# A change to a kernel

A Trainium2 kernel in raw Bass. Each change is traced through the code before it is run; then its result is given, and at the end why.

## The inputs

From the reference program:

~~~python
D_MODEL = 1024
BATCH = 1
SEQ = 256
DEPTH = 2
MEM_LEN = 256
EPS = 1e-6
SB_HEADS = 8
SB_HEAD_DIM = 64
SB_WIDTH = SB_HEADS * SB_HEAD_DIM
SB_BLOCK = 128
GLA_HEADS = 4
GLA_DK = 64
GLA_DV = 128
GLA_KW = GLA_HEADS * GLA_DK
GLA_VW = GLA_HEADS * GLA_DV
GLA_GATE_RANK = 16
GLA_GATE_TAU = 16.0
GLA_CHUNK = 64
CA_HEADS = 4
CA_HEAD_DIM = 128
CA_WIDTH = CA_HEADS * CA_HEAD_DIM
N_BRANCH = 3
IN_SPLITS = (SB_WIDTH, SB_WIDTH, SB_WIDTH, GLA_KW, GLA_KW, GLA_VW, GLA_GATE_RANK, GLA_VW, CA_WIDTH, N_BRANCH * D_MODEL)
IN_WIDTH = 3 * SB_WIDTH + 2 * GLA_KW + 2 * GLA_VW + GLA_GATE_RANK + CA_WIDTH + N_BRANCH * D_MODEL
D_FF = 2816
N_EXPERTS = 8
TOP_K = 2
D_FF_EXPERT = 3584
N_DENSE = (DEPTH + 1) // 2
N_MOE = DEPTH // 2
kernel_name = 'hybrid_sb_gla_memxattn_moe_trunk'
_drawn_inputs = setup_inputs
def setup_inputs(seed: int = 0) -> dict:
    key = jax.random.key(seed)
    ks = jax.random.split(key, 24)
    f32 = jnp.float32
    L = DEPTH
    def nrm(k, shape, fan_in):
        return jax.random.normal(k, shape, f32) * (fan_in ** -0.5)
    def gain(k, shape):
        return 1.0 + 0.1 * jax.random.normal(k, shape, f32)
    return {
        'x': jax.random.normal(ks[0], (BATCH, SEQ, D_MODEL), f32),
        'mem': jax.random.normal(ks[1], (BATCH, MEM_LEN, D_MODEL), f32),
        'mix_norm_g': gain(ks[2], (L, D_MODEL)),
        'w_in': nrm(ks[3], (L, D_MODEL, IN_WIDTH), D_MODEL),
        'sb_q_g': gain(ks[4], (L, SB_HEAD_DIM)),
        'sb_k_g': gain(ks[5], (L, SB_HEAD_DIM)),
        'gla_a_up': nrm(ks[6], (L, GLA_GATE_RANK, GLA_KW), GLA_GATE_RANK),
        'gla_a_b': 0.1 * jax.random.normal(ks[7], (L, GLA_KW), f32),
        'gla_o_g': gain(ks[8], (L, GLA_DV)),
        'ca_q_g': gain(ks[9], (L, CA_HEAD_DIM)),
        'ca_k_g': gain(ks[10], (L, CA_HEAD_DIM)),
        'mem_norm_g': gain(ks[11], (L, D_MODEL)),
        'w_mem_kv': nrm(ks[12], (L, D_MODEL, 2 * CA_WIDTH), D_MODEL),
        'w_br_sb': nrm(ks[13], (L, SB_WIDTH, D_MODEL), SB_WIDTH),
        'w_br_gla': nrm(ks[14], (L, GLA_VW, D_MODEL), GLA_VW),
        'w_br_ca': nrm(ks[15], (L, CA_WIDTH, D_MODEL), CA_WIDTH),
        'w_out': nrm(ks[16], (L, D_MODEL, D_MODEL), D_MODEL),
        'ffn_norm_g': gain(ks[17], (L, D_MODEL)),
        'ff_w_gate_up': nrm(ks[18], (N_DENSE, D_MODEL, 2 * D_FF), D_MODEL),
        'ff_w_down': nrm(ks[19], (N_DENSE, D_FF, D_MODEL), D_FF),
        'moe_w_router': nrm(ks[20], (N_MOE, D_MODEL, N_EXPERTS), D_MODEL),
        'moe_w_gate_up': nrm(ks[21], (N_MOE, N_EXPERTS, D_MODEL, 2 * D_FF_EXPERT), D_MODEL),
        'moe_w_down': nrm(ks[22], (N_MOE, N_EXPERTS, D_FF_EXPERT, D_MODEL), D_FF_EXPERT),
    }
def setup_inputs(seed=0):
    import zlib
    import numpy as np
    out = dict(_drawn_inputs(seed))
    spreads = {}
    factors = {'ca_q_g': 2.844}
    for name, (base, spread) in spreads.items():
        noise = np.random.default_rng([zlib.crc32(name.encode()), seed]).standard_normal(out[name].shape)
        drawn = base * np.exp(spread * noise) if base else spread * noise
        out[name] = __import__('jax').numpy.asarray(drawn.astype(out[name].dtype))
    for name, factor in factors.items():
        out[name] = (out[name] * factor).astype(out[name].dtype)
    return out
~~~

## The kernel

This version passes the check below. Parts that the changes do not touch are left out, as marked.

~~~python
from contextlib import ExitStack
import concourse.bass as bass
from concourse import mybir
F32 = mybir.dt.float32
F32R = mybir.dt.float32r
I32 = mybir.dt.int32
U32 = mybir.dt.uint32
ALU = mybir.AluOpType
ACT = mybir.ActivationFunctionType
AX = mybir.AxisListType
P = 128
SEQ, DM, MEM = 256, 1024, 256
NT = SEQ // P
KT = DM // P
LAYERS = 2
EPS = 1e-6
BW = 512
SB_HEADS, SB_DH = 8, 64
GLA_HEADS, GLA_DK, GLA_DV, GLA_CHUNK, GATE_RANK, GATE_TAU = 4, 64, 128, 64, 16, 16.0
CA_HEADS, CA_DH = 4, 128
BRANCHES = 3
D_FF, EXPERTS, D_EXP = 2816, 8, 3584
# ... lines 23 to 28 left out
RAW, SPLIT = 5, 5
# ... lines 30 to 33 left out
EXP_RAW, LOAD = 21, 3
# ... lines 35 to 39 left out
FF_BLOCKS = [(c, min(BW, D_FF - c)) for c in range(0, D_FF, BW)]
FF_PARTS = [FF_BLOCKS[:3], FF_BLOCKS[3:]]
# ... lines 42 to 49 left out
LANE, LANES = 32, 4
OUT = DM // LANES
# ... lines 52 to 56 left out
def column(n):
    return slice(n, n + 1) if type(n) is int else bass.ds(n, 1)
def is_first(i):
    return type(i) is int and i == 0
WIDE_BLOCKS, FEW_BLOCKS = 3, 2
CAP, FEW = WIDE_BLOCKS * LANE, FEW_BLOCKS * LANE
BLOCKS_AT = (3, 2, 3, 2, 3, 3, 2)
# ... lines 64 to 66 left out
SLOTS = EXPERTS + OVER
# ... lines 68 to 73 left out
        self.slabs, self.width, self.banks, self.taker = slabs, width, banks, taker
# ... lines 75 to 85 left out
def product_table(w_in, w_mem_kv, w_br, w_out, ff_gu, ff_down):
    table = []
    def add(name, layer, kind, lhs, slabs, width, banks, taker):
# ... lines 89 to 91 left out
        p.before = [q for q in table if q.banks & banks][-3:]
# ... lines 93 to 96 left out
    turn = [0]
    def cols(name, layer, w, c, width, lhs, taker, pair=None):
# ... lines 99 to 108 left out
    def rows(name, layer, w, r, n, lhs, banks):
# ... lines 110 to 132 left out
def trunk(nc, x_in, mem_in, mix_norm_g, w_in, sb_q_g, sb_k_g, gla_a_up, gla_a_b, gla_o_g, ca_q_g,
# ... lines 134 to 138 left out
    PRE = len(flat)
# ... lines 140 to 142 left out
    with ExitStack() as ctx:
        def sb(name, shape, dt=F32):
            return ctx.enter_context(nc.sbuf_tensor(name, shape, dt))
        def sem(name):
            return ctx.enter_context(nc.semaphore(name))
        xs = sb("xs", [P, NT, DM])
# ... lines 149 to 153 left out
        nms, nrstd = sb("nms", [P, NT]), sb("nrstd", [P, NT])
        mem_rstd = sb("mem_rstd", [P, NT])
        ident = sb("ident", [P, P])
        neg_tri = sb("neg_tri", [P, P])
        neg_one = sb("neg_one", [P, P])
        rev_tri = sb("rev_tri", [P, P])
# ... lines 160 to 165 stand in the diff
                return trunk_only.enter_context(nc.sbuf_tensor(name, shape, dt))
            qT = early("qT", [P, 4, SEQ])
            kT = early("kT", [P, 4, SEQ])
# ... lines 169 to 178 left out
            gates = early("gates", [P, NT, DM])
# ... lines 180 to 189 left out
        exp_raw = sb("exp_raw", [P, EXP_RAW, EXP_SLAB])
        yf = sb("yf", [P, 2, WIDE_BLOCKS * OUT], F32R)
        hs = sb("hs", [P, WIDE_BLOCKS * STEP[0][1] // LANES])
        xf = sb("xf", [P, WIDE_BLOCKS * OUT])
        hf = sb("hf", [P, 2, WIDE_BLOCKS * STEP[0][1] // LANES])
        sel = sb("sel", [P, NT, CAP])
# ... lines 196 to 226 left out
        iota_c = rev_tri
# ... lines 228 to 233 left out
        E = EXPERTS
# ... lines 235 to 241 left out
        count, key, rank, cap, few = (sm(240 + 8 * i, E) for i in range(5))
# ... lines 243 to 245 left out
        slot_pos, slot_comb = sm(400, NT, SLOTS + 1), sm(432, NT, SLOTS + 1)
        before, excess, start_at = sm(464, E), sm(472, E), sm(480, E)
# ... lines 248 to 250 left out
        pa = ctx.enter_context(nc.psum_tensor("pa", [P, 4 * BW], F32))
        ps = ctx.enter_context(nc.psum_tensor("ps", [P, 4 * BW], F32))
        raw_ready = [sem(f"raw_ready{i}") for i in range(RAW)]
        hi_ready, lo_ready, slab_used = sem("hi_ready"), sem("lo_ready"), sem("slab_used")
        taken = {"act": sem("act_took"), "dve": sem("dve_took"), "rows": sem("tile_took")}
# ... lines 256 to 261 left out
        consts = sem("consts")
        norm_sq, norm_ms, norm_rs, norm_done = (sem(f"norm_{n}") for n in ("sq", "ms", "rs", "done"))
        turn_ready, turn_hi, turn_lo = sem("turn_ready"), sem("turn_hi"), sem("turn_lo")
        head_ms, head_rs, head_scaled, head_done = (sem(f"head_{n}") for n in (
            "ms", "rs", "scaled", "done"))
        sb_sp, sb_uu, sb_um, sb_min, sb_exp, sb_wm, sb_hi, sb_tri, sb_u_hi, sb_u_lo = (
            sem(f"sb_{n}") for n in ("softplus", "u", "u_masked", "arg", "weight", "weight_masked",
                                     "hi", "tri", "u_hi", "u_lo"))
        gla_lg, gla_la, gla_exp, gla_dec, gla_sc, gla_zero, gla_mask, gla_state, \
            gla_o, gla_scaled, gla_hi = (sem(f"gla_{n}") for n in (
                "lg", "la", "exp", "dec", "scores", "zero", "masked", "states", "o",
                "scaled", "hi"))
        ca_max, ca_exp, ca_scaled, ca_pt, ca_ptv, ca_hi = (sem(f"ca_{n}") for n in (
            "max", "exp", "scaled", "pT_act", "pT_dve", "hi"))
        branch_lo = sem("branch_lo")
        merge_step = sem("merge_step")
        ff_h, ff_hi, ff_lo = (sem(f"ff_{n}") for n in ("h", "hi", "lo"))
        act_step, dve_step, pool_step = sem("act_step"), sem("dve_step"), sem("pool_step")
        r_const, r_assign, r_gap, r_wd, r_table = (sem(f"route_{n}") for n in (
            "consts", "assigned", "gap", "weights", "table"))
# ... lines 282 to 288 stand in the diff
            "e_silu", "e_h", "e_turned", "y_ready", "scattered", "added"))
        y_hi, last_y = sem("y_hi"), sem("last_y")
        stored, tail_scattered = sem("stored"), sem("tail_scattered")
        first_ready = [sem(f"first_ready{i}") for i in range(FIRST_RAW)]
        more_ready = [sem(f"more_ready{i}") for i in range(EXP_RAW // LOAD)]
        end_ready = [sem(f"end_ready{i}") for i in range(LOAD)]
# ... lines 295 to 302 left out
        def wait_slab(pe, i, j):
            if type(i) is int and i * EXP_SLABS + j < SINGLE:
                n = i * EXP_SLABS + j
                pe.wait_ge(first_ready[n % FIRST_RAW], 16 * (n // FIRST_RAW + 1))
            elif j >= END:
# ... lines 308 to 318 stand in the diff
            return lanes_wide(s) // LANE
        def gate_up(s, h, blocks):
            w = lanes_wide(s)
            return pa[:, 0:blocks * BW].rearrange("p (b c) -> p b c", c=BW)[:, :, h * w:(h + 1) * w]
# ... lines 323 to 407 left out
        def last_out(p):
            return p.name == "out" and p.layer == LAYERS - 1
        def first_out(p):
            return p.name == "out" and p.layer == 0
        LEFT, RIGHT = slice(0, BW), slice(BW, DM)
# ... lines 413 to 420 left out
        def residual(name, l, t):
            q = [q for q in table if q.name == name and q.layer == l][-1]
            return NT * (q.nth - 1) + t + 1
# ... lines 424 to 430 left out
        def hidden_tile(p):
            c = [q for q in table if q.name == "ff_up"].index(p)
            part = [x for x in FF_PARTS if FF_BLOCKS[c] in x][0]
            return (FF_BLOCKS[c][0] - part[0][0]) // P
        @block.sync
        def _(sp):
            sp.dma_start(hn[:, 0, :], memory_in[:, 0, :]).then_inc(first_tile[0], 16)
            sp.dma_start(gain[:, :], mem_norm_g[0].rearrange("(o d) -> o d", o=1)
                         .broadcast_to([P, DM])).then_inc(first_gain, 16)
            sp.dma_start(hn[:, 1, :], memory_in[:, 1, :]).then_inc(first_tile[1], 16)
# ... lines 441 to 448 stand in the diff
                        sp.wait_ge(branch_lo, BRANCHES + 2)
                    elif j == 4:
                        sp.wait_ge(ca_max, LAYERS)
                    elif j == 20:
                        sp.wait_ge(slab_used, branch1.end)
                    elif j == 5:
# ... lines 455 to 466 stand in the diff
                    sp.dma_start(exp_slots[j], moe_slabs[0, n // LOAD, :, n % LOAD, :])\
                        .then_inc(first_ready[n], 16)
                    yield
            def single_slabs(e, i, js):
                for j in js:
                    sp.wait_ge(slab_used, i * EXP_SLABS + (PRE + j + 1 - FIRST_RAW))
# ... lines 473 to 475 left out
            def expert_slabs(e, i):
                for j in range(0, END, LOAD):
                    sp.wait_ge(slab_used, i * EXP_SLABS + (PRE + j + LOAD - EXP_RAW))
                    n, at = j % EXP_RAW, place(i, j)
# ... lines 480 to 483 left out
                for j in range(END, EXP_SLABS):
                    sp.wait_ge(slab_used, i * EXP_SLABS + (PRE + j + 1 - EXP_RAW))
# ... lines 486 to 489 left out
            for s, src in enumerate(flat):
                if s == 2:
                    sp.dma_start(xs[:, :, :], tokens).then_inc(x_loaded, 16)
# ... lines 493 to 498 stand in the diff
                if len(src.shape) == 3:
                    dst = dst.rearrange("p (k n) -> p k n", k=src.shape[1])
                sp.dma_start(dst, src).then_inc(raw_ready[s % RAW], 16)
                for _ in range(EARLY.get(PRE - s, 0)):
# ... lines 503 to 505 left out
            for n in range(EXP_RAW // LOAD):
                sp.sem_inc(more_ready[n], load_ready(SINGLE_SLOTS, n * LOAD) - 16)
            for n in range(LOAD):
                sp.sem_inc(end_ready[n], SINGLE_SLOTS * 16)
            single_slabs(0, 0, range(FIRST_RAW, EXP_SLABS))
            sp.wait_ge(r_table, 1)
# ... lines 512 to 522 left out
        def _(pool):
            steps = 0
            def link(ins):
                nonlocal steps
                steps += 1
                ins.then_inc(pool_step, 1)
                pool.wait_ge(pool_step, steps)
# ... lines 530 to 673 left out
            def side_work(p):
                l = p.layer
                for name in side_names(p):
                    yield name, (head_work() if name == "head" else sb_work(l) if name == "sb"
                                 else gla_work(l) if name == "gla" else ca_work(l) if name == "ca"
                                 else ff_work())
# ... lines 680 to 685 stand in the diff
                                    base=0, pattern=[[1, P]], channel_multiplier=-1))
            link(pool.iota(iota_c[:, :], pattern=[[1, P]], base=1, channel_multiplier=0,
                           allow_small_or_imprecise_dtypes=True))
# ... lines 689 to 699 left out
        def _(act):
            steps = 0
            def link(ins):
                nonlocal steps
                steps += 1
                ins.then_inc(act_step, 1)
                act.wait_ge(act_step, steps)
            def split(s):
                act.wait_ge(raw_ready[s % RAW], 16 * (s // RAW + 1))
                if s >= SPLIT:
                    act.wait_ge(slab_used, s - SPLIT + 1)
# ... lines 711 to 721 left out
            visits = 0
            def visit():
                nonlocal visits
# ... lines 725 to 732 stand in the diff
                nonlocal turns
                turns += 1
                act.wait_ge(turn_ready, turns)
# ... lines 736 to 754 left out
            def x_norm(l):
# ... lines 756 to 759 left out
                for t in range(NT):
                    if l > 0:
                        act.wait_ge(taken["rows"], residual("ff_down", l - 1, t))
                    square(xs, t)
            def x_turn(l):
                yield
                yield
                for t in range(NT):
                    turned(xt1, ps, t)
# ... lines 769 to 775 stand in the diff
                    .then_inc(route_act, 1)
            def edge(p, at):
                if (p.name, at) == ("branch2", "tile1"):
                    turned(xt0, ps, 0)
                elif (p.name, at) == ("out", "first") or (p is first_gate and at == "first"):
# ... lines 781 to 787 stand in the diff
                    route_left(0, 1)
                    act.preload_act_table_set("exp_and_others")
                    route_left(1, 2)
            def bank(p, t):
# ... lines 792 to 795 left out
            def product(p, side, finish):
# ... lines 797 to 802 left out
                act.wait_ge(slab_used, p.end)
# ... lines 804 to 819 left out
                if p.name == "gla_a":
                    at = min(p.banks) * BW
# ... lines 822 to 880 left out
            def gla_work(l):
# ... lines 882 to 909 left out
                for par in range(2):
                    src = ps[:, par * BW:(par + 1) * BW].rearrange("p (b t d) -> p t b d", b=2, t=NT)
# ... lines 912 to 925 left out
            def ca_work(l):
# ... lines 927 to 930 left out
                for a in range(NT * CA_HEADS):
                    if a == CA_HEADS:
                        yield
                    ins = act.activation(probs[:, a, :], ps[:, a * MEM:(a + 1) * MEM], ACT.Exp,
                                         bias=ms[:, a:a + 1], scale=CA_DH ** -0.5,
                                         accum_out=rstd[:, a:a + 1])
# ... lines 937 to 961 left out
            def side_work(p):
                l = p.layer
                for name in side_names(p):
                    yield name, (head_work() if name == "head" else sb_work(l) if name == "sb"
                                 else gla_work(l) if name == "gla" else ca_work(l) if name == "ca"
                                 else ff_work(p.width, hidden_tile(p)))
            in_order(side_work, product, {"start": start, "memory": memory, "x_norm": x_norm,
                                          "x_turn": x_turn, "ffn_tokens": ffn_norm})
            act.wait_ge(taken["rows"], residual("out", LAYERS - 1, 1))
            square(xs, 1)
            act.wait_ge(r_gap, 1)
            act.activation(wd, wd, ACT.Exp).then_inc(r_wd, 1)
            act.preload_act_table_set("silu_and_others")
            def output(n, blocks):
                act.wait_ge(slab_used, n * EXP_SLABS + PRE)
                act.activation(yf[:, 0, 0:blocks * OUT], ps[:, 0:blocks * OUT], ACT.Copy)\
                    .then_inc(y_hi, 1)
            def expert(i, blocks, blocks_ago, blocks_next):
# ... lines 980 to 982 left out
                for s in range(STEPS):
                    used += GU[s]
                    act.wait_ge(slab_used, used)
# ... lines 986 to 1001 left out
        def _(dve):
            steps = 0
            def link(ins):
                nonlocal steps
                steps += 1
                ins.then_inc(dve_step, 1)
                dve.wait_ge(dve_step, steps)
# ... lines 1009 to 1041 left out
            turns = 0
# ... lines 1043 to 1107 left out
            def route_scale(t, turns):
# ... lines 1109 to 1111 left out
                dve.tensor_scalar(hn[:, t, :], hn[:, t, :], nrstd[:, t:t + 1], None, ALU.mult)\
                    .then_inc(norm_done, 1)
# ... lines 1114 to 1125 left out
            def take(p, t):
# ... lines 1127 to 1129 left out
                    dve.wait_ge(tile_done, tiles_done)
                elif not last_out(p):
                    dve.wait_ge(slab_used, p.end)
# ... lines 1133 to 1147 stand in the diff
                    link(dve.tensor_tensor(xs[:, t, LEFT], pa[:, t * DM:t * DM + BW],
                                           xs[:, t, LEFT], ALU.add))
                    route_gain(p.layer, t, LEFT)
                    dve.tensor_tensor(xs[:, t, RIGHT], pa[:, t * DM + BW:(t + 1) * DM],
                                      xs[:, t, RIGHT], ALU.add).then_inc(taken["rows"], 1)
                    dve.wait_ge(taken["rows"], count)
                    route_gain(p.layer, t, RIGHT)
                    return
                if p.name in ("out", "ff_down"):
                    dve.tensor_tensor(xs[:, t, :], pa[:, t * DM:(t + 1) * DM], xs[:, t, :], ALU.add)\
                        .then_inc(taken["rows"], 1)
                    dve.wait_ge(taken["rows"], count)
                    return
                b = int(p.name[-1])
                dve.wait_ge(taken["act"], acts_before(p))
                dst = hn if b == 0 else gates
                dve.tensor_tensor(dst[:, t, :], pa[:, t * DM:(t + 1) * DM], gates[:, t, :], ALU.mult)\
                    .then_inc(taken["rows"], 1)
                dve.wait_ge(taken["rows"], count)
# ... lines 1167 to 1264 left out
            def gla_work(l):
# ... lines 1266 to 1324 left out
                for t in range(NT):
                    cols = slice(t * P, (t + 1) * P)
# ... lines 1327 to 1371 left out
            def ff_work(width, k0):
# ... lines 1373 to 1376 left out
                for t in range(NT):
                    cols = slice(t * P, (t + 1) * P)
# ... lines 1379 to 1410 left out
            dve.tensor_tensor(assign, pick1, pick2, ALU.add).then_inc(r_assign, 1)
# ... lines 1412 to 1414 left out
            link(dve.scalar_tensor_tensor(out=pos, in0=pa[:, BW:BW + NT * E]
                                          .rearrange("p (t e) -> p t e", t=NT), scalar=1.0,
                                          in1=assign, op0=ALU.add, op1=ALU.mult))
            for t in range(NT):
                dve.tensor_scalar(sel[:, t, :], iota_c[:, 0:CAP], pos[:, t, 0:1], None,
                                  ALU.is_equal).then_inc(sel_ready, 1)
# ... lines 1421 to 1430 stand in the diff
            dve.tensor_tensor(wd, wd, nrstd[:, :], ALU.mult).then_inc(r_gap, 1)
            def slot_tables():
                dve.sem_inc(added, NT)
# ... lines 1434 to 1483 left out
                for t in range(NT):
                    link(dve.tensor_tensor(mtmp, mk, pos[:, t:t + 1, :].broadcast_to(every_slot),
                                           ALU.mult))
                    link(dve.tensor_reduce(slot_pos[:, t, 0:SLOTS], mtmp, AX.X, ALU.add))
                    link(dve.tensor_tensor(slot_pos[:, t, E:SLOTS], slot_pos[:, t, E:SLOTS], base,
                                           ALU.subtract))
                    link(dve.tensor_tensor(mtmp, mk, comb[:, t:t + 1, :].broadcast_to(every_slot),
# ... lines 1491 to 1496 stand in the diff
            by_lane = ps[:, :].rearrange("p (g t c) -> p g t c", g=LANES, t=NT)
            xs_lane = xs[:, :, :].rearrange("p t (g c) -> p t g c", g=LANES)
# ... lines 1499 to 1505 left out
            def choose(i, blocks):
                dve.wait_ge(selt_turned, i + 1)
                for b in range(blocks):
                    ins = dve.tensor_scalar(selT[:, b, :], ps[:, DM:DM + SEQ], row_no[:, b:b + 1],
# ... lines 1510 to 1518 stand in the diff
                                  yf[:, 0, 0:blocks * OUT].bitcast(F32), ALU.subtract)\
                    .then_inc(y_ready, 1)
            def expert(i, blocks, blocks_ago, blocks_next):
# ... lines 1522 to 1524 left out
                for s in range(STEPS):
# ... lines 1526 to 1528 left out
                    dve.wait_ge(slab_used, used)
                    dve.wait_ge(e_silu, i * STEPS + (s + 1))
                    dve.tensor_tensor(hidden_rows(s, blocks), gate_up(s, 1, blocks),
                                      hidden_rows(s, blocks), ALU.mult).then_inc(e_h, 1)
# ... lines 1533 to 1557 left out
        def _(pe):
# ... lines 1559 to 1566 left out
            def turn_tokens(normed, banks, t, first=False):
# ... lines 1568 to 1573 left out
                src = start_x[t] if first else hn[:, t, :]
# ... lines 1575 to 1604 left out
            def turn_weighted(t):
# ... lines 1606 to 1609 left out
                pe.wait_ge(route_h, 2 * (t + 1))
                for k in range(KT):
                    ins = pe.transpose(ps[:, t * DM + k * P:t * DM + (k + 1) * P],
                                       hn[:, t, k * P:(k + 1) * P], ident[:, :])
# ... lines 1614 to 1631 stand in the diff
                ins.then_inc(route_logit, 1)
            def merged_turn(l, t):
                pe.wait_ge(merge_step, NT * (BRANCHES * (l + 1) - 1) + t + 1)
# ... lines 1635 to 1639 left out
            def product(p, side, finish):
                if p.name.startswith("branch"):
                    pe.wait_ge(branch_lo, BRANCHES * p.layer + int(p.name[-1]) + 1)
# ... lines 1643 to 1646 left out
                def ready(tiles):
                    if p.kind == "cols":
                        banks = {b + t for t in tiles}
                    else:
                        banks = {b + 2 * t + c for t in tiles for c in range(2)}
# ... lines 1652 to 1660 left out
                def multiply(n, tiles):
# ... lines 1662 to 1673 left out
                    for kk in range(per):
                        k = n * per + kk
                        for t in tiles:
                            hi, lo = (lhs[:, h, k, t * P:(t + 1) * P] for h in range(2))
                            for c in range(0, p.width, BW):
                                w = min(BW, p.width - c)
                                at = kk * p.width + c
# ... lines 1681 to 1687 left out
                def multiply_halves(group, t):
                    for c in range(2):
                        for i, n in enumerate(group):
                            s = p.first + n
                            hi, lo = (lhs[:, h, n, t * P:(t + 1) * P] for h in range(2))
                            at = slice(c * BW, (c + 1) * BW)
                            ins = passes(pa[:, t * DM + c * BW:t * DM + (c + 1) * BW], hi, lo,
                                         w_hi[:, s % SPLIT, at], w_lo[:, s % SPLIT, at],
                                         False, n == kts - 1)
# ... lines 1697 to 1706 stand in the diff
                            ready(range(NT))
                        multiply(group[0], range(NT)).then_inc(slab_used, 1)
                        side()
                        continue
                    for t in range(NT):
# ... lines 1712 to 1718 left out
                        for i, n in enumerate(group):
                            ins = multiply(n, [t])
                            last = n == group[-1]
                            if t == NT - 1:
                                ins.then_inc(slab_used, 1)
# ... lines 1724 to 1794 left out
            def gla_work(l):
# ... lines 1796 to 1824 left out
                for b in range(2):
                    for t in range(NT):
                        for h in range(2):
                            r = slice(h * GLA_DK, (h + 1) * GLA_DK)
                            cols = slice(t * P, (t + 1) * P)
                            at = (2 + h) * BW + (b * NT + t) * P
                            mm(ps[:, at:at + P], kiT[r, b, cols], qdT[r, b, cols],
                               b == 0 and t == 0, True)
                for c in range(3):
                    t, r = c // 2, slice((c % 2) * GLA_CHUNK, (c % 2 + 1) * GLA_CHUNK)
                    for b in range(2):
                        for h in range(2):
                            head = 2 * b + h
                            at = (c % 2) * BW + (c // 2) * 256 + b * GLA_DV
# ... lines 1839 to 1848 left out
                for b in range(2):
                    for t in range(NT):
                        for h in range(2):
                            head, at = 2 * b + h, h * BW + (b * NT + t) * P
                            mm(ps[:, at:at + P], scT[:, h * 4 + b * NT + t, :],
                               gv[:, t, head * GLA_DV:(head + 1) * GLA_DV], b == 0 and t == 0, False)
                for b in range(2):
                    for c in range(1, 4):
                        for h in range(2):
                            r = slice(h * GLA_DK, (h + 1) * GLA_DK)
                            o = slice((c % 2) * GLA_CHUNK, (c % 2 + 1) * GLA_CHUNK)
                            at = h * BW + (b * NT + c // 2) * P
# ... lines 1861 to 1875 left out
            def ca_work(l):
# ... lines 1877 to 1879 left out
                for t in range(NT):
                    for h in range(CA_HEADS):
                        at = (t * CA_HEADS + h) * MEM
# ... lines 1883 to 1892 left out
                for m in range(NT):
                    for t in range(NT):
                        for h in range(CA_HEADS):
                            at = m * 2 * BW + h * SEQ + t * P
# ... lines 1897 to 1922 left out
            def side_work(p):
                l = p.layer
                for name in side_names(p):
                    yield name, (head_work() if name == "head" else sb_work(l) if name == "sb"
                                 else gla_work(l) if name == "gla" else ca_work(l) if name == "ca"
                                 else ff_work(p.width))
# ... lines 1929 to 1935 stand in the diff
            mm(pa[:, BW:BW + NT * E], utri[:, :], assign.rearrange("p t e -> p (t e)"), True, False)
            mm(pa[:, BW + E:BW + 2 * E], ones[:, :], assign[:, 0, :], False, True)\
                .then_inc(route_pos, 1)
            mm(pa[:, 3 * BW:3 * BW + E], ones[:, :], assign[:, 0, :], True, False)
# ... lines 1940 to 1955 stand in the diff
                pe.wait_ge(selt_ready, n)
                pe.wait_ge(y_ready, n)
# ... lines 1958 to 1976 left out
            def turn_choice(i):
                if not is_first(i):
                    pe.wait_ge(added, i * NT + NT)
                pe.wait_ge(pos_ready, i + 1)
# ... lines 1981 to 1984 left out
            def expert(i, blocks, blocks_ago, blocks_next):
                j = 0
                def gate_and_up(s, part):
# ... lines 1988 to 1998 stand in the diff
                                             xf[:, (b * KT + k) * LANE:(b * KT + k + 1) * LANE],
                                             exp_slots[place(i, j)][:, c:c + w],
                                             k == 0, k == KT - 1)
                        ins.then_inc(slab_used, 1)
                        j += 1
                def down(s, part):
# ... lines 2005 to 2008 left out
                    for q in part:
                        wait_slab(pe, i, j)
                        for kk in range(n):
                            k = q * n + kk
                            for b in range(blocks):
                                for g in range(LANES):
                                    c = kk * DM + g * OUT
                                    ins = mm(lane(ps, g)[:, b * OUT:(b + 1) * OUT],
                                             hf[:, s % 2, (b * chunks + k) * LANE:
                                                (b * chunks + k + 1) * LANE],
                                             exp_slots[place(i, j)][:, c:c + OUT],
                                             s == 0 and k == 0 and b * OUT % BW == 0,
# ... lines 2021 to 2030 stand in the diff
                gate_and_up(1, range(2))
                if not is_first(i):
# ... lines 2033 to 2035 left out
                for s in range(2, STEPS):
                    pe.wait_ge(e_h, i * STEPS + s)
                    gate_and_up(s, range(GU[s]))
                    if s < STEPS - 1:
# ... lines 2040 to 2047 stand in the diff
            pe.wait_ge(r_table, 1)
            slots = pe.value_load(slot_i[0:1, 0:1], min_val=EXPERTS, max_val=SLOTS)
            for i in range(1, len(BLOCKS_AT)):
# ... lines 2051 to 2053 left out
            pe.wait_ge(x_ready, banks_before(slots + 1))
            pe.wait_ge(selt_ready, slots)
            pe.wait_ge(last_y, 1)
            for t, bank in enumerate((ps, pa)):
                scatter_last(t, bank).then_inc(tail_scattered, 1)
# ... lines 2059 to 2061 left out
def expert_slabs_in_order(gate_up, down):
# ... lines 2063 to 2077 left out
    def rows_of_down(s):
        c, w = STEP[s]
        rows = down[:, c:c + w].reshape(EXPERTS, LANES, w // P, LANE, DM)
# ... lines 2081 to 2107 left out
~~~

## The check

Each version is built for the chip and then run in the instruction-level simulator with its race detector on. The run must end, and the outputs must be finite and agree with the reference within bounds. A version can fail by a data race, a semaphore race, a deadlock, NaN or inf, wrong values, a read of memory that it has not written, or a refusal by the build. The simulator fills memory that was never written with NaN and refuses most reads of bytes that still belong to an earlier tile. The race detector takes semaphore waits and drains, with what follows from them, as order. Queue order serves between TensorE's matmuls and transposes, except in the row-tile case below; on another engine it does not order a compute instruction's write after an earlier compute instruction's read, whatever the distance. It also counts as data races, when nothing orders them, two engines on one PSUM bank and 32-partition quadrant, reads included; two matmuls from different row tiles of one tiling mode into one bank and quadrant; and two Pool instructions in which different Q7 cores both read or both write the same 16 partitions, the cores being counted from each operand's start partition. A wait on an engine's compute instruction covers its earlier compute instructions. Most reads of SBUF or PSUM bytes last written under another tensor's name are refused, padding included.

## Change 1, to the kernel above

~~~diff
--- before.py
+++ after.py
@@ -160,6 +160,7 @@
         slot_i = sb("slot_i", [1, 1 + EXPERTS + OVER], I32)
         topu = sb("topu", [P, NT, EXPERTS], U32)
         route_w = sb("route_w", [P, KT, EXPERTS])
+        route_g = sb("route_g", [P, KT])
         hn = sb("hn", [P, NT, DM])
         with ExitStack() as trunk_only:
             def early(name, shape, dt=F32):
@@ -282,7 +283,7 @@
         route_loaded, route_h, route_turned, route_act, route_dve, route_logit, route_pos, \
             route_count = (sem(f"route_{n}") for n in (
                 "w_loaded", "h", "turned", "x_act", "x_dve", "logits", "positions", "counts"))
-        sel_ready = sem("sel_ready")
+        sel_ready, route_sum, route_folded = sem("sel_ready"), sem("route_sum"), sem("route_folded")
         gathered, x_ready, pos_ready, selt_turned, selt_ready = (sem(n) for n in (
             "gathered", "x_ready", "pos_ready", "selt_turned", "selt_ready"))
         e_silu, e_h, e_turned, y_ready, scattered, added = (sem(n) for n in (
@@ -308,11 +309,16 @@
                 pe.wait_ge(end_ready[j - END], i * 16 + 16)
             elif j % LOAD == 0:
                 pe.wait_ge(more_ready[j % EXP_RAW // LOAD], load_ready(i, j))
-        def token_banks(blocks):
-            return [range(b, min(b + 2, blocks)) for b in range(0, blocks, 2)]
+        def token_banks(i, blocks):
+            return [range(b, min(b + (1 if is_first(i) else 2), blocks))
+                    for b in range(0, blocks, 1 if is_first(i) else 2)]
+        def token_column(i, b):
+            if is_first(i):
+                return (b + 1) * BW
+            return DM + (BW if type(i) is int and i == 1 else 0) + b * OUT
         def banks_before(i):
             known = min(i, len(BLOCKS_AT)) if type(i) is int else len(BLOCKS_AT)
-            return sum(len(token_banks(b)) for b in BLOCKS_AT[:known]) + (i - known)
+            return sum(len(token_banks(n, b)) for n, b in enumerate(BLOCKS_AT[:known])) + (i - known)
         def lanes_wide(s):
             return STEP[s][1] // LANES
         def hidden_chunks(s):
@@ -441,8 +447,10 @@
             EARLY = {24: 1, 20: 1, 16: 1, 15: 1, 13: 1, 12: 1, 10: 1, 4: 1, 3: 1, 2: 1, 1: 2}
             branch1 = [p for p in table if p.name == "branch1"][-1]
             last_gate = [p for p in table if p.name == "gate1"][-1]
+            def after_last(*turn):
+                return max(s + 1 for s in range(PRE - RAW, PRE) if s % RAW in turn)
             def first_slabs():
-                for j in (21, 0, 1, 2, 3, 4, 20, 5, 6, 7, 17, 18, 9, 10, 11, 12, 13, 14, 15, 8, 16, 19):
+                for j in (21, 0, 1, 2, 3, 4, 20, 5, 6, 7, 17, 18, 8, 9, 10, 13, 11, 14, 12, 15, 16, 19):
                     if j == 0:
                         sp.wait_ge(branch_lo, BRANCHES + 1)
                     elif j == 1:
@@ -455,12 +463,26 @@
                         sp.wait_ge(branch_lo, BRANCHES + 3)
                     elif j == 17:
                         sp.wait_ge(slab_used, last_gate.end)
+                    elif j == 8:
+                        sp.wait_ge(merge_step, NT * BRANCHES * LAYERS)
                     elif j == 9:
-                        sp.wait_ge(lo_ready, PRE)
+                        sp.wait_ge(lo_ready, after_last(0, 1))
+                    elif j == 10:
+                        sp.wait_ge(lo_ready, after_last(2, 3))
+                    elif j == 13:
+                        sp.wait_ge(slab_used, after_last(3, 4))
                     elif j == 11:
-                        sp.wait_ge(slab_used, PRE)
-                    elif j == 8:
-                        sp.wait_ge(norm_done, NT * 3 * LAYERS)
+                        sp.wait_ge(lo_ready, after_last(4))
+                        sp.wait_ge(slab_used, after_last(0))
+                    elif j == 14:
+                        sp.wait_ge(slab_used, after_last(0, 1))
+                    elif j == 12:
+                        sp.wait_ge(slab_used, after_last(1, 2))
+                    elif j == 15:
+                        sp.wait_ge(slab_used, after_last(2, 3))
+                    elif j == 16:
+                        sp.wait_ge(slab_used, after_last(4))
+                        sp.wait_ge(route_h, 2 * NT + 4)
                     elif j == 19:
                         sp.wait_ge(route_logit, NT)
                     n = (PLACES.index(j) - TURN) % FIRST_RAW
@@ -493,6 +515,10 @@
                 if s == 8 * RAW:
                     sp.dma_start(route_w[:, :, :], moe_router[0].rearrange("(k p) n -> p k n", p=P))\
                         .then_inc(route_loaded, 16)
+                    with nc.allow_non_contiguous_dma(reason="1024 numbers, once"):
+                        sp.dma_start(route_g[:, :],
+                                     ffn_norm_g[LAYERS - 1].rearrange("(k p) -> p k", p=P))\
+                            .then_inc(route_loaded, 16)
                 if s >= RAW:
                     sp.wait_ge(lo_ready, s - RAW + 1)
                 dst = raw_slot(s)[:, 0:sizes[s]]
@@ -680,6 +706,10 @@
             in_order(side_work, product, {"start": start, "memory": memory, "x_norm": x_norm,
                                           "x_turn": x_turn, "ffn_tokens": ffn_norm})
             pool.wait_ge(turn_ready, NT * (TURNS * LAYERS - 1))
+            pool.wait_ge(route_loaded, 32)
+            pool.tensor_tensor(route_w[:, :, :], route_w[:, :, :],
+                               route_g[:, :].unsqueeze(2).broadcast_to([P, KT, E]), ALU.mult)\
+                .then_inc(route_folded, 1)
             link(pool.memset(ones[:, :], 1.0))
             link(pool.memset(utri[:, :], 1.0))
             link(pool.affine_select(out=utri[:, :], in_=utri[:, :], compare_op=ALU.is_gt, fill=0.0,
@@ -725,8 +755,13 @@
                 visits += 1
                 act.wait_ge(side_ready, visits)
                 return visits
-            def square(src, t):
-                act.activation(gates[:, t, :], src[:, t, :], ACT.Square, accum_out=nms[:, t:t + 1])\
+            def square(src, t, last=False):
+                if last and t == 0:
+                    act.wait_ge(turn_lo, turns)
+                elif last:
+                    act.wait_ge(route_dve, 1)
+                dump = ps[:, (1 - t) * DM:(2 - t) * DM] if last else gates[:, t, :]
+                act.activation(dump, src[:, t, :], ACT.Square, accum_out=nms[:, t:t + 1])\
                     .then_inc(norm_sq, 1)
             turns = 0
             def turned(dst, banks, t):
@@ -769,7 +804,7 @@
                 yield
             def ffn_norm(l):
                 act.wait_ge(taken["rows"], residual("out", l, 1))
-                square(xs, 1)
+                square(xs, 1, l == LAYERS - 1)
             def route_left(t, turns):
                 act.wait_ge(route_turned, turns)
                 act.activation(route_x[:, t, LEFT_K, :], turned_half(t, LEFT), ACT.Copy)\
@@ -781,7 +816,7 @@
                     turned(xt0, ps, 1)
                 elif (p.name, at) == ("out", "tile0"):
                     act.wait_ge(taken["rows"], residual("out", p.layer, 0))
-                    square(xs, 0)
+                    square(xs, 0, last_out(p))
                 elif first_out(p) and at == "tile1":
                     turned(xt0, ps, 0)
                 elif last_out(p) and at == "tile1":
@@ -1133,15 +1168,17 @@
                 count = NT * (p.nth - 1) + t + 1
                 if last_out(p) and t == NT - 1:
                     dve.wait_ge(left_done, 1)
-                    link(dve.tensor_tensor(xs[:, t, LEFT], pa[:, t * DM:t * DM + BW],
-                                           xs[:, t, LEFT], ALU.add))
+                    dve.tensor_tensor(xs[:, t, LEFT], pa[:, t * DM:t * DM + BW],
+                                      xs[:, t, LEFT], ALU.add).then_inc(route_sum, 1)
+                    dve.wait_ge(route_sum, 1)
                     route_gain(p.layer, t, LEFT)
                     route_right(0, 1)
                     route_scale(0, 1)
                     dve.wait_ge(slab_used, p.end)
                     dve.tensor_tensor(xs[:, t, RIGHT], pa[:, t * DM + BW:(t + 1) * DM],
-                                      xs[:, t, RIGHT], ALU.add).then_inc(taken["rows"], 1)
-                    dve.wait_ge(taken["rows"], count)
+                                      xs[:, t, RIGHT], ALU.add).then_inc(route_sum, 1)
+                    dve.wait_ge(route_sum, 2)
+                    dve.sem_inc(taken["rows"], 1)
                     route_gain(p.layer, t, RIGHT)
                     return
                 if p.name == "out" and t == NT - 1:
@@ -1421,10 +1458,11 @@
             dve.wait_ge(route_count, 1)
             link(dve.tensor_copy(count, pa[:, 3 * BW:3 * BW + E]))
             def turn_tokens(i, blocks):
-                for n, part in enumerate(token_banks(blocks)):
-                    cols = slice(part[0] * OUT, (part[-1] + 1) * OUT)
+                for n, part in enumerate(token_banks(i, blocks)):
+                    at, w = token_column(i, part[0]), len(part) * OUT
                     dve.wait_ge(gathered, banks_before(i) + (n + 1))
-                    dve.transpose(xf[:, cols], ps[:, DM:2 * DM][:, cols]).then_inc(x_ready, 1)
+                    dve.transpose(xf[:, part[0] * OUT:part[0] * OUT + w], ps[:, at:at + w])\
+                        .then_inc(x_ready, 1)
             turn_tokens(0, blocks_of(0))
             link(dve.memset(slot_pos, 0.0))
             link(dve.tensor_tensor(wd.unsqueeze(2), top[:, :, 1:2], top[:, :, 0:1], ALU.subtract))
@@ -1491,6 +1529,12 @@
                                            ALU.mult))
                     link(dve.tensor_reduce(slot_comb[:, t, 1:1 + SLOTS], mtmp, AX.X, ALU.add))
                 name_positions(0)
+                dve.wait_ge(pos_ready, 1)
+                name_tokens(1)
+            def name_tokens(i):
+                for t in range(NT):
+                    dve.tensor_scalar(sel[:, t, :], iota_c[:, 0:CAP], slot_pos[:, t, column(i)],
+                                      None, ALU.is_equal).then_inc(sel_ready, 1)
             def name_positions(i):
                 dve.tensor_copy(pos_now.unsqueeze(2), slot_pos[:, :, column(i)])\
                     .then_inc(pos_ready, 1)
@@ -1510,9 +1554,8 @@
                                             None, ALU.is_equal)
                 ins.then_inc(selt_ready, 1)
                 name_positions(i + 1)
-                for t in range(NT):
-                    dve.tensor_scalar(sel[:, t, :], iota_c[:, 0:CAP], slot_pos[:, t, column(i + 1)],
-                                      None, ALU.is_equal).then_inc(sel_ready, 1)
+                if not is_first(i):
+                    name_tokens(i + 1)
             def output_lo(n, blocks):
                 dve.wait_ge(y_hi, n)
                 dve.tensor_tensor(yf[:, 1, 0:blocks * OUT], ps[:, 0:blocks * OUT],
@@ -1614,18 +1657,20 @@
                 ins.then_inc(turn_ready, 1)
                 turns += 1
             def route_turn(t, k_half, parts):
-                pe.wait_ge(route_h, parts)
                 if t == 0:
+                    pe.wait_ge(taken["rows"], residual("out", LAYERS - 1, 0))
                     pe.wait_ge(turn_lo, turns)
+                else:
+                    pe.wait_ge(route_sum, parts)
                 for k in range(*k_half):
                     ins = pe.transpose(ps[:, t * DM + k * P:t * DM + (k + 1) * P],
-                                       hn[:, t, k * P:(k + 1) * P], ident[:, :])
+                                       xs[:, t, k * P:(k + 1) * P], ident[:, :])
                 ins.then_inc(route_turned, 1)
             def route_scores(t):
                 for half, evacuated in enumerate((route_act, route_dve)):
                     pe.wait_ge(evacuated, t + 1)
                     if t == 0:
-                        pe.wait_ge(route_loaded, 16)
+                        pe.wait_ge(route_folded, 1)
                     for k in range(half * KT // 2, (half + 1) * KT // 2):
                         ins = pe.matmul(pa[:, t * DM:t * DM + E], route_x[:, t, k, :],
                                         route_w[:, k, :], start=k == 0, stop=k == KT - 1)
@@ -1697,10 +1742,11 @@
                             if c == 1:
                                 ins.then_inc(slab_used, 1)
                             if (c, i) == (1, 1):
-                                route_turn(1, (0, KT // 2), 2 * NT + 3)
+                                pe.wait_ge(norm_sq, NT * 3 * LAYERS - 1)
+                                route_turn(1, (0, KT // 2), 1)
                         if c == 0:
                             ins.then_inc(left_done, 1)
-                            route_turn(0, (0, KT), 2 * NT + 2)
+                            route_turn(0, (0, KT), 0)
                 for g, group in enumerate(p.groups):
                     if g not in p.by_tile:
                         if g == 0:
@@ -1929,7 +1975,7 @@
             in_order(side_work, product, {"start": start, "memory": memory, "x_norm": x_norm,
                                           "x_turn": x_turn, "ffn_tokens": ffn_norm})
             route_scores(0)
-            route_turn(1, (KT // 2, KT), 2 * NT + 4)
+            route_turn(1, (KT // 2, KT), 2)
             route_scores(1)
             idle_turns(3, 3)
             pe.wait_ge(r_assign, 1)
@@ -1940,16 +1986,18 @@
             mm(pa[:, 3 * BW:3 * BW + E], ones[:, :], assign[:, 1, :], False, True)\
                 .then_inc(route_count, 1)
             def gather(n, blocks):
-                pe.wait_ge(sel_ready, (n + 1) * NT)
+                ends = [part[-1] for part in token_banks(n, blocks)]
                 for b in range(blocks):
-                    at = DM + b * OUT
+                    at = token_column(n, b)
                     for t in range(NT):
+                        if b == 0:
+                            pe.wait_ge(sel_ready, n * NT + (t + 1))
                         for g in range(LANES):
                             ins = mm(lane(ps, g)[:, at:at + OUT],
                                      sel[:, t, b * LANE:(b + 1) * LANE],
                                      hn[:, t, g * OUT:(g + 1) * OUT],
                                      at % BW == 0 and t == 0, t == NT - 1)
-                    if b % 2 or b == blocks - 1:
+                    if b in ends:
                         ins.then_inc(gathered, 1)
             gather(0, blocks_of(0))
             def scatter_slot(n, blocks):
@@ -1988,11 +2036,15 @@
                     nonlocal j
                     w = 2 * lanes_wide(s)
                     n = KT // GU[s]
+                    banks = token_banks(i, blocks)
                     for q in part:
                         wait_slab(pe, i, j)
                         for kk in range(n):
                             k = q * n + kk
                             for b in range(blocks):
+                                for m, bank in enumerate(banks):
+                                    if s == 0 and k == 0 and b == bank[0]:
+                                        pe.wait_ge(x_ready, banks_before(i) + (m + 1))
                                 for g in range(LANES):
                                     c = kk * LANES * w + g * w
                                     ins = mm(lane(pa, g)[:, b * BW:b * BW + w],
@@ -2021,10 +2073,10 @@
                                              s == STEPS - 1 and k == HT_END - 1)
                         ins.then_inc(slab_used, 1)
                         j += 1
-                pe.wait_ge(x_ready, banks_before(i + 1))
                 gate_and_up(0, range(GU[0]))
                 if is_first(i):
                     turn_choice(i)
+                    gather(1, blocks_next)
                 else:
                     scatter_slot(i, blocks_ago)
                 pe.wait_ge(e_h, i * STEPS + 1)
@@ -2040,8 +2092,9 @@
                         down(s - 1, range(DN[s - 1]))
                 half = DN[STEPS - 2] // 2
                 down(STEPS - 2, range(half))
-                pe.wait_ge(selt_ready, i + 1)
-                gather(i + 1, blocks_next)
+                if not is_first(i):
+                    pe.wait_ge(selt_ready, i + 1)
+                    gather(i + 1, blocks_next)
                 down(STEPS - 2, range(half, 2 * half))
                 down(STEPS - 1, range(DN[STEPS - 1]))
             expert(0, blocks_of(0), 0, blocks_of(1))
~~~

### Trace

1. The hunks, in order.
- `route_g` is new, [128, 8] F32 in SBUF.
- `route_sum` and `route_folded` are new semaphores.
- `token_banks`, `token_column` and `banks_before`: slot 0 uses one bank per block; slot 1 starts at column 1536.
- sync `first_slabs`: order and waits change. j==8 now waits `merge_step` 12, where it waited `norm_done` 12. j==9..16 get waits on `lo_ready`, `slab_used` and `route_h`.
- sync: a strided load of `route_g` also increments `route_loaded`.
- Pool: `route_w *= route_g`.
- ACT: `square` gains `last`, with its dump in `ps`. It is passed by `ffn_norm` and by the "tile0" edge.
- DVE `take`: the sums increment `route_sum`, then `sem_inc(taken["rows"])`.
- DVE `turn_tokens` and `name_tokens`: new columns; the slot-1 `sel` is made early.
- PE: `route_turn` transposes `xs`, with new waits; `route_scores` waits `route_folded`.
- PE: `gather`, `gate_and_up` and `expert`: per-bank waits and an early `gather(1)`.

2. Is the fold of the router gain sound? `route_loaded` receives 16 + 16, and Pool waits for 32, so both loads are whole. The Pool product has SBUF operands only, which is legal. PE waits `route_folded` 1 before reading `route_w`. Mathematically (x·g)W = x·(gW), so untouched `xs` with folded weights gives the same logits. The 4-byte strided load stands under `allow_non_contiguous_dma`, 1024 descriptors in all, far below 65,535 per engine.

3. Does the last "out" product deadlock? PE increments `left_done` at the end of c == 0, then `route_turn(0, …, 0)` waits for the tile 0 rows and `turn_lo`. DVE took tile 0 earlier in its queue. At (c, i) == (1, 1), PE waits `norm_sq` 11 and `route_sum` 1. Three norms of two tiles per layer give 12 squares, so 11 is the tile 0 square of the last layer. ACT makes it on the "tile0" edge after the tile 0 rows and `turn_lo`. `route_sum` 1 needs `left_done`. No cycle appears here.

4. Is the dump of that tile 0 square safe? t = 0 gives `ps[:, 1024:2048]`, banks 2 and 3. The earlier user was the turned tile 1 of the merge, read by ACT itself and by DVE; `act.wait_ge(turn_lo, turns)` covers the DVE reads. PE next writes bank 2 after `norm_sq` 11. Meanwhile `route_turn(0)` uses banks 0 and 1, which are disjoint. fp32 output from ScalarE to PSUM is legal.

5. Is `xs` read by PE while DVE writes it? For tile 1, PE reads LEFT after `route_sum` 1; the second half waits `route_sum` 2. `taken["rows"]` rises only after DVE has waited `route_sum` 2, so its meaning is kept.

6. Gather of slot 0: blocks 0, 1, 2 go to columns 512, 1024 and 1536, banks 1, 2 and 3. DVE waits `gathered` 1, 2, 3 and transposes each. `gate_and_up` waits `x_ready` 1, 2, 3 before the first use of each block. `turn_choice(0)` then writes bank 2 and `gather(1)` writes bank 3 (2 blocks × 256 = 512 columns), both after `x_ready` 3. The outputs of `down` use columns 0 to 767, banks 0 and 1, already evacuated. `banks_before(1)` = 3 and `banks_before(2)` = 4, so the counts agree.

7. Is `sel` overwritten too early? `name_tokens(1)` runs in `slot_tables`, after `turn_tokens(0)` waited `gathered` 3, the last gather of slot 0. `sel_ready` becomes 3 and 4, matching `n * NT + (t + 1)` for n = 1. `choose(0)` skips `name_tokens`, and `choose(1)` makes slot 2. Its `slot_pos` inputs are covered by the `link` waits.

8. Which accesses did the old wait of j==8 protect? `gates` is made with `early(...)`, so its bytes are given back with `trunk_only`, and `exp_raw` is allocated afterwards, 21 slots over the freed space. The first expert slabs are loaded into it while the trunk still ends. `square` used `gates[:, t, :]` as its dump up to the last norm. `norm_done` 12 implied `nrstd` of tile 1, and so a completed last square. The new `merge_step` 12 ends only with the merges, before the "out" product adds to `xs`. It is therefore sound only if no later square touches `gates`.

9. Are both last-layer squares moved to `ps`? Tile 0: `square(xs, 0, last_out(p))`, yes. Tile 1: `ffn_norm` has `square(xs, 1, l == LAYERS - 1)`. But ACT's queue after `in_order` still reads `act.wait_ge(taken["rows"], residual("out", LAYERS - 1, 1))` and then `square(xs, 1)`. No hunk touches it, so `last` is False and the dump is `gates[:, 1, :]`. This is the twelfth square; a call of `ffn_norm(1)` besides would make thirteen against the constant 12. Even if that call existed, this write to `gates` would stay.

10. Does any other wait order this ACT write with the slab DMA? It starts after the tile 1 rows, when all of "out" has been multiplied. j==8 is issued from `merge_step` 12, before that product ends. The later waits are `lo_ready` (slab splitting), `slab_used` (PE), `route_h` 8 (DVE gains) and `route_logit` 2. `route_logit` needs `route_act`, whose last increment comes from `route_left(1, 2)` ahead of the tail square. None follows the tail square. In the other direction, ACT waits on no `first_ready` before the square. `PLACES` and the exact offsets are left out, but whichever first slab covers `gates[:, 1, :]` has no ordering wait. The removed `norm_done` wait was the only printed one that gave it.

11. The effect: DMA writes of expert weights and ScalarE's write of squares meet in the same SBUF bytes, unordered. If the square lands last, the expert weights are also corrupted. The race detector reports the pair first, since it does not depend on timing.

12. Weighing: the fold, the counts of `route_sum`, `norm_sq`, `gathered` and `x_ready`, and the PSUM banks all close. The tail `square(xs, 1)` into `gates` against the first expert slabs remains open and holds on every schedule. The residual doubt is the unseen placement of `gates` within `exp_raw`. The forecast is a data race in SBUF.

Verdict before the run: it fails with a data race (chance of passing: 12 in 100).

### Result

The version failed with a data race.

~~~text
RaceCondition: Single-core race (core 0)
WRITE(gates) without proper synchronization with prior op WRITE(exp_raw) that updates first_ready8 to 16, but this WRITE only waited on first_ready8 >= 0. The prior op is SDMA packets on HWDGE queue of SP (qSPDynamicHW) engines 0,1,2,3,4,5,6,7,8,9,10,11,12,13,14,15 (#246 on engine 0).
Prior Instruction I-528 :  SP DMACopy wait:S[merge_step]>=12 out=[dt.float32@exp_raw_set+16384:[[43008, 128], [1, 2048]]] in=[dt.float32@in_moe_slabs_set+1576960:[[6144, 128], [1, 2048]]] queue=qSPDynamicHW mode=Copy oob_is_err=True cce_op=AluOpType.bypass single_packet=False ant_dge_precooked=True  update:S[first_ready8]+=16
Current Instruction I-2394 : ACT Activation wait:S[tile_took]>=20 out=[dt.float32@gates_set+1024:[[2048, 128], [1, 1024]], dt.float32@nms_set+1:[[2, 128], [1, 1]]] in=[dt.float32@xs_set+1024:[[2048, 128], [1, 1024]], 0, 1, 0] func=ActivationFunctionType.Square  update:S[norm_sq]++1
~~~

## Trying a fix

Steps 9 and 10 found it: ACT's tail `square(xs, 1)`, after `tile_took` 20, dumps into `gates` at +1024, while the slab DMA behind `first_ready8` waits only for `merge_step` 12. The tail needs `last=True`, plus a wait for ACT's own reads of the new dump's banks.

~~~diff
--- before.py
+++ after.py
@@ -1004,5 +1004,6 @@
                                           "x_turn": x_turn, "ffn_tokens": ffn_norm})
             act.wait_ge(taken["rows"], residual("out", LAYERS - 1, 1))
-            square(xs, 1)
+            act.wait_ge(route_act, NT)
+            square(xs, 1, True)
             act.wait_ge(r_gap, 1)
             act.activation(wd, wd, ACT.Exp).then_inc(r_wd, 1)
~~~

The last square then dumps into `ps[:, 0:DM]`, so `gates` is left alone. `route_dve` 1 covers DVE's read of tile 0's transposes, and `route_act` 2 covers ACT's copies, both already issued, so no cycle arises. `gather(0)` writes bank 1 after `sel_ready`, which likely follows the scale that needs this square. The risks are left-out lines: where `idle_turns` writes, and whether another reordered slab load meets a live trunk tensor. Chance of passing: 82 in 100.

The patched version passed the check.

The pass confirms that the unflagged tail square was the fault. The patched version was not run on a chip. The patch cures it, with more order than needed: the dump takes banks 0 and 1, and of ACT's two copies `route_left(1, 2)` reads tile 1's part, so `route_act` 1 would serve. The lines of `turned_half` are left out, so which bank each copy reads is taken from its tile argument.

## Why change 1 failed

The deciding rule is the check's: two writes to the same bytes, those of TensorE's matmuls and transposes among themselves apart, need an order made by waits or drains. In the kernel before the change, j == 8 waited for `norm_done` to reach `NT * 3 * LAYERS`, which follows the last square; part of that chain is in left-out lines.

A chip would be harmed: engines and DMA run unsynchronised, and squares landing after the slab replace expert weights. Not run on a chip.

The trace in hindsight. The forecast before the first run was right, by the real cause. Step 9 decided it, and steps 8 and 10 supplied the shared bytes and the missing order. Recounted: `merge_step` 2 × 3 × 2 = 12, `route_h` 2 × 2 + 4 = 8, `norm_sq` 12 − 1 = 11, `banks_before` 3 and 4.

The placement of `gates` under `exp_raw` rested on left-out lines; the run settled that they overlap. Step 4 names a read "by ACT itself" of the merge's turned tile 1, yet closes only the DVE reads; the ACT part rests on left-out lines, and the patched version keeps that code and passes. Whether `ffn_norm(1)` is ever called stays unprinted; likely it is not.

To carry over. When a DMA into reused bytes is issued earlier because a scratch output was moved elsewhere, list every call that still reads or writes the old scratch, including calls outside the helper that got the flag, and find for each that shares bytes with the DMA the wait or drain that orders the two.
